# A change to a kernel

A Trainium2 kernel in raw Bass for eight cores. Each change is traced through the code before it is run; then its result is given, and at the end why.

## The inputs

From the reference program:

~~~python
D_MODEL = 2048
BATCH = 1
SEQ = 256
DEPTH = 1
NSA_HEADS = 16
NSA_KV_HEADS = 4
NSA_Q_PER_KV = NSA_HEADS // NSA_KV_HEADS
NSA_HEAD_DIM = 128
CMP_BLOCK = 32
CMP_STRIDE = 16
SLC_BLOCK = 64
SLC_TOP = 16
WINDOW = 512
Q_BLOCK = 128
ROPE_THETA = 500000.0
ROPE_DIM = NSA_HEAD_DIM // 4
SSM_D_INNER = D_MODEL
SSM_HEAD_DIM = 64
SSM_HEADS = SSM_D_INNER // SSM_HEAD_DIM
SSM_GROUPS = 4
SSM_HEADS_PER_GROUP = SSM_HEADS // SSM_GROUPS
SSM_STATE = 128
SSM_CONV = 4
SSM_CHUNK = 128
SSM_CONV_CH = SSM_D_INNER + 2 * SSM_GROUPS * SSM_STATE
PEER_HEADS = 8
PEER_N_KEYS = 128
PEER_N_EXPERTS = PEER_N_KEYS * PEER_N_KEYS
PEER_D_KEY = 256
PEER_TOPK = 16
TOKEN_BLOCK = 128
Q_COLS = NSA_HEADS * NSA_HEAD_DIM
KV_COLS = 3 * 2 * NSA_KV_HEADS * NSA_HEAD_DIM
NSA_GATE_COLS = 3 * NSA_HEADS
Z_COLS = SSM_D_INNER
XBC_COLS = SSM_CONV_CH
DT_COLS = SSM_HEADS
MERGE_COLS = 2 * D_MODEL
IN_SIZES = (Q_COLS, KV_COLS, NSA_GATE_COLS, Z_COLS, XBC_COLS, DT_COLS, MERGE_COLS)
EPS = 1e-6
~~~

The reference program's inputs, by name, type and shape, before any split over the cores:

~~~text
x: float32 [1, 256, 2048]
attn_norm: float32 [1, 2048]
w_in: float32 [1, 2048, 14416]
gate_bias: float32 [1, 2, 2048]
nsa_cmp_pos: float32 [1, 2, 32, 128]
nsa_cmp_w1: float32 [1, 2, 4096, 128]
nsa_cmp_b1: float32 [1, 2, 128]
nsa_cmp_w2: float32 [1, 2, 128, 128]
ssm_conv_w: float32 [1, 4, 3072]
ssm_conv_b: float32 [1, 3072]
ssm_dt_bias: float32 [1, 32]
ssm_a_log: float32 [1, 32]
ssm_d: float32 [1, 32]
ssm_norm: float32 [1, 2048]
w_branch_nsa: float32 [1, 2048, 2048]
w_branch_ssm: float32 [1, 2048, 2048]
w_out: float32 [1, 2048, 2048]
ffn_norm: float32 [1, 2048]
peer_w_q: float32 [1, 2048, 2048]
peer_sub_keys: float32 [1, 8, 2, 128, 128]
peer_u: float32 [1, 16384, 2048]
peer_v: float32 [1, 16384, 2048]
final_norm: float32 [2048]
~~~

## The kernel

This version passes the check below. Parts that the changes do not touch are left out, as marked.

~~~python
from contextlib import ExitStack
import numpy as np
import concourse.bass as bass
from concourse import mybir
from concourse.alu_op_type import AluOpType as ALU
ACT = mybir.ActivationFunctionType
AX = mybir.AxisListType
F32 = mybir.dt.float32
F32R = mybir.dt.float32r
U32 = mybir.dt.uint32
I32 = mybir.dt.int32
I16 = mybir.dt.int16
BF16 = mybir.dt.bfloat16
P = 128
# ... lines 15 to 17 left out
S = 256
ST = S // P
OWN = S // CORES
OWN_AT = S - OWN
J = P // OWN
COLS = D // J
EPS = 1e-6
NEG = -1e30
FLOOR = -3.0e38
HEADS, GROUPS, HD = 16, 4, 128
R = HEADS // GROUPS
SCALE = HD ** -0.5
CB, CS = 32, 16
NC = S // CS - CB // CS + 1
GN = GROUPS * NC
ROPE = HD // 4
THETA = 500000.0
SH, SHG, SPD = 32, 8, 64
CONV = 4
X_T, B_T = 16, 4
PH, NKEY, TOPK = 8, 128, 16
PASSES = PH // J
EXPERTS = PASSES * TOPK
PIECE = 2048
SLOTS = 9
# ... lines 43 to 50 stand in the diff
C_IDENT, C_ONES, C_TRI, C_SAME, C_IOTA = 0, P, 2 * P, 3 * P, 4 * P
C_END = C_IOTA + 16
T_MASK, T_CB, T_C01, T_TRI, T_QCOS, T_QSIN = 0, S, S + NC, S + 2 * NC, S + 2 * NC + ST * OWN, \
    S + 2 * NC + ST * OWN + ROPE // 2
T_END = T_QSIN + ROPE // 2
V_AN, V_CW, V_CBI, V_B1, V_POS, V_DTB, V_AL, V_D, V_W2 = 0, 16, 112, 136, 138, 202, 234, 266, 298
V_END = V_W2 + 2 * P
GIVEN = (V_END + T_END + 15) // 16 * 16
O_SN, O_FFN, O_FIN = range(3)
def stream_order():
    of = lambda kind, n=KT: [(kind, i) for i in range(n)]
    def spread_over(heavy, light):
        out, taken = [], 0
        for n, piece in enumerate(heavy):
            upto = (n + 1) * len(light) // len(heavy)
            out += [piece] + light[taken:upto]
            taken = upto
        return out
    mg0, bn = of("mg0"), of("bn")
    first = spread_over(of("cmpk", 4) + of("cmpv", 4) + of("slck", 4), of("q") + of("z")[:4]) + of("w1", 4)
    first += spread_over(of("wink", 4) + of("v", 8), of("z")[4:] + mg0[:8])
    second = spread_over(of("b", B_T) + of("x", X_T), of("c", 4) + mg0[8:] + of("mg1") + bn[:AFTER_X])
    return [("small", 0)] + first + second + bn[AFTER_X:] + of("bs") + of("wo") + of("wqa", 8) + of("wqb", 8)
STREAM = stream_order()
AT = {piece: n for n, piece in enumerate(STREAM)}
# ... lines 76 to 78 left out
LAST = {"q": 15, "z": 15, "mg0": 15, "c": 3, "mg1": 15, "bn": 15, "bs": 15, "wo": 15, "wqa": 7, "wqb": 7}
BANK_OF = {"q": 2, "z": 3, "mg0": 2, "c": 3, "mg1": 3, "bn": 2, "bs": 3, "wo": 2, "wqa": 3, "wqb": 2}
BEFORE_IN_BANK = {"mg0": "q", "c": "z", "mg1": "c", "bn": "mg0", "bs": "mg1", "wo": "bn", "wqa": "bs", "wqb": "wo"}
READ_BY = {"q": ("q_raw", 1), "z": ("z_ready", 1), "mg0": ("gate_ready", 1), "c": ("c_kept", 1), "mg1": ("gate_ready", 2),
# ... lines 83 to 85 left out
def core_tables(core):
# ... lines 87 to 96 left out
    for st in range(ST):
# ... lines 98 to 104 left out
    table[:, T_QCOS:T_QCOS + half] = np.tile(np.cos(own), (J, 1))
    table[:, T_QSIN:T_QSIN + half] = np.tile(np.sin(own), (J, 1))
    return table, key_table.astype(np.float32)
class Steps:
    def __init__(self, eng, sem):
        self.eng, self.sem, self.n = eng, sem, 0
    def mark(self, ins):
        self.n += 1
        ins.then_inc(self.sem, 1)
    def wait(self):
        self.eng.wait_ge(self.sem, self.n)
    def __call__(self, ins):
        self.mark(ins)
        self.wait()
    def apart(self, ins):
        self(ins)
        self.eng.nop(nofuse=True)
def build(nc, a):
    with ExitStack() as ctx:
        def sb(name, n, dt=F32, stack=ctx):
            return stack.enter_context(nc.sbuf_tensor(name + "_sb", [P, n], dt))
        def sem(name):
            return ctx.enter_context(nc.semaphore(name))
        with ExitStack() as as_rounded:
            ring_lo = sb("ring_lo", SLOTS * PIECE, F32R, as_rounded)
            h_hi = sb("h_hi", KT * S, F32R, as_rounded)
            w_hi = sb("w_hi", 2 * PIECE, F32R, as_rounded)
# ... lines 132 to 138 stand in the diff
        mT = sb("mT", ST * SH * OWN)
        vtok = sb("vtok", ST * 2 * 512)
        bT = kT[:, 0:B_T * S]
        conv_buf = sb("conv_buf", 2 * S)
        xs_buf = sb("xs_buf", 2 * S)
        c_T = sb("c_T", GROUPS * OWN)
        q_row, z_row, g0_row, g1_row, sq_row = (sb(n, COLS) for n in ("q_row", "z_row", "g0_row", "g1_row", "sq_row"))
        c_pre = q_row[:, 0:S]
        qT = sb("qT", 512)
        oT = qT
        late_rows = late[:, 0:4 * COLS]
        x2_row, h2_row, fT = (late[:, n * COLS:(n + 1) * COLS] for n in (4, 5, 6))
        kc, vc = sb("kc", GN), sb("vc", GROUPS * HD)
        dtT = conv_buf[:, 0:S]
        hid_row, hid = xs_buf[:, 0:P], xs_buf[:, P:P + 2 * GN]
        const, given = sb("const", C_END), sb("given", GIVEN)
        par, table = given[:, 0:V_END], given[:, V_END:V_END + T_END]
        dt_s = sb("dt_s", 64 * 9)
        key_table, blocks = sb("key_table", 2 * S), sb("blocks", P)
        stat = sb("stat", 160)
        own_x = sb("own_x", COLS)
        pick = g0_row
        id_f, id_low, weight = sb("id_f", EXPERTS), sb("id_low", EXPERTS), sb("weight", EXPERTS)
        rest, count = sb("rest", 2 * EXPERTS), sb("count", EXPERTS)
        v_rows = sb("v_rows", EXPERTS, I32)
        parts = sb("parts", PARTS * EXPERTS, BF16)
        shares = sb("shares", 4 * PARTS * OWN, BF16)
        tri_short = sb("tri_short", P, BF16)
        gate = sb("gate", 64)
        expert, last_rows = sb("expert", EXPERTS, I32), sb("last_rows", QUARTERS, I32)
        dot, act_row, choice_gate = sb("dot", EXPERTS), sb("act_row", EXPERTS), sb("choice_gate", EXPERTS)
        bank = [ctx.enter_context(nc.psum_tensor(f"bank{i}", [P, 512], F32)) for i in range(8)]
        ident, ones, tri, same = (const[:, c:c + P] for c in (C_IDENT, C_ONES, C_TRI, C_SAME))
# ... lines 172 to 176 left out
        def slot_ap(n, width=PIECE):
            at = (n % SLOTS) * PIECE
            return ring[:, at:at + width]
        bias_rows = {"mg0": g0_row[0:J, :], "mg1": g1_row[0:J, :]}
        norm_rows = late[0:J, 4 * COLS:7 * COLS]
# ... lines 182 to 193 left out
        ids_diag = [tok[:, s * 2048:(s + 1) * 2048] for s in range(PASSES)]
        ids_all = mT[:, 0:EXPERTS * P // 2].bitcast(I16)
        unread = top.bitcast(BF16)
# ... lines 197 to 199 left out
        hi_ready, lo_ready = sem("hi_ready"), sem("lo_ready")
        tile_kept = sem("tile_kept")
        v_step, a_step = sem("v_step"), sem("a_step")
        x_in = [sem(f"x_in{c}") for c in range(4)]
        E = {}
        def ev(name):
            if name not in E:
                E[name] = sem(name)
            return E[name]
        block = ctx.enter_context(nc.Block())
        def out_of(kind, i):
            return FIRST_OUT[kind] + i
        def lo_ap(n):
            at = (n % SLOTS) * PIECE
            return ring_lo[:, at:at + PIECE]
        def hi_of(m):
            return w_hi[:, (m % 2) * PIECE:(m % 2 + 1) * PIECE]
        def wait_used(eng, kind, i):
            eng.wait_ge(piece_used, AT[kind, i] + 1)
        def wait_product(eng, kind):
            wait_used(eng, kind, LAST[kind])
        def own_bank(kind):
            return bank[BANK_OF[kind]]
        gathers = [("u", e) for e in range(LEAD)]
        for e in range(EXPERTS):
# ... lines 225 to 233 stand in the diff
            return shares[:, (e % 4) * PARTS * OWN:(e % 4 + 1) * PARTS * OWN]
        def sum_ap(e):
            return bank[2 + e // 5][:, (e % 5) * PARTS * OWN:(e % 5 + 1) * PARTS * OWN]
        def gather_no(kind, e):
            return N_STREAM + gathers.index((kind, e))
        def gather_round(n):
            return (n - N_STREAM) // SLOTS + 1
        @block.sync
        def _(sp):
            for c in range(4):
                sp.dma_start(tok[:, c * 1024:(c + 1) * 1024], a["x_T"][c]).then_inc(x_in[c], 16)
            for n, (kind, i) in enumerate(STREAM):
                if n >= SLOTS:
                    sp.wait_ge(piece_used, n - SLOTS + 1)
                width = KT * SMALL if kind == "small" else PIECE
                sp.dma_start(slot_ap(n, width), a[kind][i]).then_inc(landed[n % SLOTS], 16)
            sp.wait_ge(ev("out_ready"), 1)
            sp.dma_start(a["out"], h2_row).then_inc(ev("stored"), 16)
            sp.wait_ge(ev("stored"), 16)
        @block.tensor
        def _(pe):
            def use_piece(n):
                pe.wait_ge(landed[n % SLOTS], 16 * (n // SLOTS + 1))
            def wait_bank_read(o):
                if 2 <= o < FIRST_OUT["b"] + 2:
# ... lines 259 to 295 left out
            def wait_own_bank_read(kind):
                if kind in BEFORE_IN_BANK:
                    name, count = READ_BY[BEFORE_IN_BANK[kind]]
                    pe.wait_ge(ev(name), count)
            def own_piece(n, kind, i, lhs, per=1):
# ... lines 301 to 304 left out
                for k in range(per):
                    kt = i * per + k
                    for j in range(J):
                        at = k * J * cols + j * cols
# ... lines 309 to 311 left out
            def add_bias(kind):
                pe.wait_ge(ev("bias_in"), 48)
                for j in range(J):
                    mm = pe.matmul(own_bank(kind)[j * OWN:(j + 1) * OWN, :], blocks[0:J, j * OWN:(j + 1) * OWN],
                                   bias_rows[kind], start=False, stop=True)
                mm.then_inc(ev("biased"), 1)
            def spread_norms():
# ... lines 319 to 321 left out
                for n in range(3):
                    pe.matmul(bank[(0, 1, 6)[n]][:, :], blocks[0:J, :], norm_rows[:, n * COLS:(n + 1) * COLS], start=True, stop=True)\
                      .then_inc(ev("norm_spread"), 1)
            def from_rows(x):
                return lambda kt: x[:, (kt % J) * P + (kt // J) * OWN:(kt % J) * P + (kt // J + 1) * OWN]
            def turn_rows(x, out, done, n=J):
                for i in range(n):
                    mm = pe.transpose(out[:, i * P:(i + 1) * P], x[:, i * P:(i + 1) * P], ident)
                mm.then_inc(done, 1)
# ... lines 331 to 342 left out
            def small_piece(n):
                w = slot_ap(n)
                use_piece(n)
                for k in range(KT):
                    if k % 4 == 0:
                        pe.wait_ge(ev("h_ready"), k // 4 + 1)
                    j = k % J
                    pe.matmul(bank[6][j * OWN:(j + 1) * OWN, 0:S], w[:, k * SMALL:k * SMALL + SH],
                              tok[:, k * S:(k + 1) * S], start=(k < J), stop=(k >= KT - J))
# ... lines 352 to 428 left out
            def decay_sums():
# ... lines 430 to 432 left out
                pe.matmul(bank[4][:, 96:128], ones, dta[:, 0:SH], start=True, stop=False)
                pe.matmul(bank[4][:, 96:128], tri, dta[:, SH:2 * SH], start=False, stop=True).then_inc(ev("acs_sum"), 1)
            def own_decay_sums():
                pe.wait_ge(ev("own_sums"), 1)
                pe.wait_ge(ev("gates"), 1)
                for half in range(2):
                    mm = pe.matmul(bank[5 + half][:, :], ones, own_sums[:, half * 512:(half + 1) * 512], start=True, stop=True)
# ... lines 440 to 479 left out
            def join_rows(x, out, done):
                pe.matmul(out[:, 0:1], same, x, start=True, stop=True).then_inc(done, 1)
            def turn_own_x(c):
                pe.wait_ge(x_in[c], 16)
                for q in range(KT // J):
                    at = (c * (KT // J) + q) * S
# ... lines 486 to 491 left out
            for c in range(4):
                pe.wait_ge(ev("sq_added"), c + 1)
                for k in range(2):
                    mm = pe.matmul(bank[7][:, 0:S], ones, sq_pair(c)[:, k * S:(k + 1) * S], start=(c + k == 0),
# ... lines 496 to 553 left out
                elif (kind, i) == ("x", 2):
                    c_times_b()
                if kind == "x" and i >= 2:
                    turn_x(i - 2)
                if kind in bias_rows and i == LAST[kind]:
                    add_bias(kind)
                if (kind, i) == ("bn", 10):
                    turn_x(X_T - 2)
                if (kind, i) == ("bn", 12):
                    turn_x(X_T - 1)
                    spread_norms()
            ssm_out()
            pe.wait_ge(ev("yn_ready"), 1)
            turn_rows(h2_row, bank[4], ev("yn_turned"))
            pe.wait_ge(ev("f_kept"), 1)
            for i in range(KT):
                own_piece(AT["bs", i], "bs", i, from_rows(fT))
            pe.wait_ge(ev("merged"), 1)
            turn_rows(g1_row, bank[5], ev("merged_turned"))
            pe.wait_ge(ev("f_kept"), 2)
            for i in range(KT):
                own_piece(AT["wo", i], "wo", i, from_rows(fT))
            pe.wait_ge(ev("norm_kept"), 3)
            pe.wait_ge(ev("x2_sq"), 1)
            join_rows(stat[:, 0:1], bank[6], ev("x2_sum"))
# ... lines 579 to 587 stand in the diff
                            pe.matmul(bank[(0, 1, 6, 7)[j]][:, :], same[rows, :], h2_row[rows, :], start=True, stop=True)\
                              .then_inc(ev("h_rep"), 1)
                pe.wait_ge(ev("pq_kept"), s + 1)
                turn_rows(q_row, bank[4], ev("pq_turned"), 2)
                pe.wait_ge(ev("pqT_kept"), s + 1)
                if s == 0:
                    pe.wait_ge(ev("sub_keys_in"), 16)
                else:
                    pe.wait_ge(ev("key_scores_kept"), s)
                for c in range(2):
                    for j in range(J):
                        at = ((s * J + j) * 2 + c) * NKEY
                        mm = pe.matmul(bank[5][j * OWN:(j + 1) * OWN, c * NKEY:(c + 1) * NKEY],
                                       qT[:, c * P + j * OWN:c * P + (j + 1) * OWN], sub_keys[:, at:at + NKEY],
                                       start=True, stop=True)
                mm.then_inc(ev("key_scores"), 1)
            pe.wait_ge(ev("h_rep_kept"), J)
            for j in range(J):
# ... lines 606 to 625 stand in the diff
                pe.wait_ge(gathered[n % SLOTS], 16 * gather_round(n))
                pe.wait_ge(ev("picked"), e + 1)
                by_block = slot_ap(n).rearrange("p (h q j c) -> p h j q c", h=2, q=2, j=J)
                for h in range(2):
                    for j in range(J):
# ... lines 631 to 644 stand in the diff
                pe.wait_ge(gathered[n % SLOTS], 16 * gather_round(n))
                for j in range(J):
                    at = q * QUARTER + j * P
                    mm = pe.matmul(bank[q // 2][j * OWN:(j + 1) * OWN, (q % 2) * P:(q % 2 + 1) * P],
                                   pick_ap(e), slot_ap(gather_no("v", e))[:, at:at + P],
                                   start=False, stop=(q % 2 == 1))
                mm.then_inc(ev("quarter_done"), 1)
            def join_half(h):
                pe.wait_ge(ev("x3_sq"), h + 1)
                mm = pe.matmul(bank[6][:, 0:1], same, stat[:, 80 + h:81 + h], start=(h == 0), stop=(h == 1))
                if h == 1:
                    mm.then_inc(ev("x3_sum"), 1)
            pe.wait_ge(ev("picked"), EXPERTS)
            for q in range(QUARTERS):
                last_quarter(q)
            join_half(0)
            join_half(1)
        @block.gpsimd
        def _(pool):
            pool.memset(ones, 1.0).then_inc(ev("shapes_made"), 1)
            pool.wait_ge(ev("shapes_made"), 1)
            pool.affine_select(ident, ones, pattern=[[-1, P]], compare_op=ALU.is_equal, fill=0.0, base=0,
                               channel_multiplier=1).then_inc(ev("shapes_made"), 1)
            pool.affine_select(tri, ones, pattern=[[1, P]], compare_op=ALU.is_ge, fill=0.0, base=0,
                               channel_multiplier=-1).then_inc(ev("shapes_made"), 1)
# ... lines 670 to 672 left out
            pool.dma_start(blocks[0:J, :], a["blocks"]).then_inc(ev("bias_in"), 16)
            for n, kind in enumerate(bias_rows):
                pool.dma_start(bias_rows[kind], a["row_par"][:, n * COLS:(n + 1) * COLS]).then_inc(ev("bias_in"), 16)
            for c in range(4):
                pool.wait_ge(ev("h_ready"), c + 1)
                pool.tensor_copy(h_end[:, c * 256:(c + 1) * 256].rearrange("p (k t) -> p k t", k=4),
                                 tok[:, c * 1024:(c + 1) * 1024].rearrange("p (k t) -> p k t", k=4)[:, :, S - 64:S])\
                    .then_inc(ev("h_end"), 1)
            wait_used(pool, "x", X_T - 1)
            pool.dma_start(norm_rows, a["row_par"][:, 2 * COLS:]).then_inc(ev("norms_in"), 16)
            pool.wait_ge(ev("m_ready"), ST)
            pool.dma_start(sub_keys[:, :], a["sub_keys"]).then_inc(ev("sub_keys_in"), 16)
            for m, (kind, e) in enumerate(gathers):
                n = N_STREAM + m
                if kind == "u" and e % TOPK == 0:
                    pool.wait_ge(ev("expert_ready"), e // TOPK + 1)
                if m < SLOTS:
                    pool.wait_ge(piece_used, n - SLOTS + 1)
                else:
                    last_kind, last = gathers[m - SLOTS]
                    pool.wait_ge(ev("u_used" if last_kind == "u" else "v_used"), last + 1)
                if (kind, e) == ("v", EXPERTS - 1):
                    pool.wait_ge(ev("last_rows_ready"), 1)
                    for q in range(QUARTERS):
                        if q > 0:
                            last_kind, last = gathers[m + q - SLOTS]
                            pool.wait_ge(ev("u_used" if last_kind == "u" else "v_used"), last + 1)
                        pool.indirect_dma_start(slot_ap(n)[:, q * QUARTER:(q + 1) * QUARTER], None,
# ... lines 701 to 708 stand in the diff
                        .then_inc(gathered[n % SLOTS], 16)
                else:
                    pool.indirect_dma_start(slot_ap(n), None, a["peer_" + kind],
                                            bass.IndirectOffsetOnAxis(ap=expert[:, e:e + 1], axis=0))\
                        .then_inc(gathered[n % SLOTS], 16)
        @block.scalar
        def _(act):
            st = Steps(act, a_step)
            act.dma_start(given[:, :], a["given"]).then_inc(ev("given_in"), 16)
            def copy(out, x):
                return act.activation(out, x, ACT.Copy)
            def root(src, count):
                act.wait_ge(ev(src), count)
                act.activation(stat[:, 2:3], stat[:, 1:2], ACT.Sqrt).then_inc(ev(src + "_root"), 1)
            for c in range(4):
                act.wait_ge(x_in[c], 16)
                act.activation(kT[:, c * 1024:(c + 1) * 1024], tok[:, c * 1024:(c + 1) * 1024], ACT.Square)\
                   .then_inc(ev("sq_ready"), 1)
            act.dma_start(key_table[0:ROPE, :], a["key_table"]).then_inc(ev("key_table_in"), 16)
            act.wait_ge(ev("x_var"), 1)
            act.activation(mT[:, S:2 * S], mT[:, 0:S], ACT.Sqrt).then_inc(ev("x_root"), 1)
            def split_hi(m):
                n = AT[HEAVY[m]]
                act.wait_ge(landed[n % SLOTS], 16 * (n // SLOTS + 1))
                if m >= 2:
                    wait_used(act, *HEAVY[m - 2])
                copy(hi_of(m), slot_ap(n)).then_inc(hi_ready, 1)
            split_hi(0)
            for c in range(4):
                act.wait_ge(ev("h_ready"), c + 1)
                copy(h_hi[:, c * 1024:(c + 1) * 1024], tok[:, c * 1024:(c + 1) * 1024]).then_inc(ev("h_hi"), 1)
            act.wait_ge(ev("own_x_turned"), 4)
            copy(own_x[:, :], bank[4][:, :]).then_inc(ev("own_x_kept"), 1)
            def keep_dt():
                wait_used(act, "small", 0)
                copy(dtT[:, :], bank[6][:, 0:S]).then_inc(ev("dt_kept"), 1)
                act.activation(gate[:, 0:12], bank[5][:, 0:12], ACT.Sigmoid).then_inc(ev("gates"), 1)
            def keep_tile(kind, i):
# ... lines 747 to 750 left out
                copy(kT[:, at:at + S], bank[out_of(kind, i) % 2][:, 0:S]).then_inc(tile_kept, 1)
            def keep_values(b):
                wait_used(act, "v", 4 * b + 3)
                for t in range(ST):
                    copy(vtok[:, (b * ST + t) * 512:(b * ST + t + 1) * 512], bank[t][:, :]).then_inc(tile_kept, 1)
# ... lines 756 to 766 left out
            def keep_x(i):
                act.wait_ge(ev("x_turned"), i + 1)
                copy(tok[:, :].rearrange("p (s f) -> p s f", s=ST)[:, :, i * P:(i + 1) * P],
                     bank[4 + i % 2][:, 0:S].rearrange("p (s f) -> p s f", s=ST)).then_inc(ev("x_kept"), 1)
            def exp_scores(g):
                act.wait_ge(ev("scored"), g + 1)
                for b in range(2):
                    part = probs[g % 2][:, b * S:(b + 1) * S]
                    act.activation(part, part, ACT.Exp, bias=stat[:, 16 + g * 2 + b:17 + g * 2 + b],
                                   accum_out=stat[:, 32 + g * 2 + b:33 + g * 2 + b]).then_inc(ev("exps"), 1)
            def keep_probs(g):
# ... lines 778 to 780 left out
                copy(probs_T[g % 2], bank[6][:, :]).then_inc(ev("probs_kept"), 1)
# ... lines 782 to 784 left out
            def keep_norms():
                for n in range(3):
                    act.wait_ge(ev("norm_spread"), n + 1)
                    copy(own_par(n), bank[(0, 1, 6)[n]][:, :]).then_inc(ev("norm_kept"), 1)
            for n, (kind, i) in enumerate(STREAM[:AT["bs", 0]]):
# ... lines 790 to 803 left out
                elif (kind, i) == ("q", 15):
                    wait_product(act, "q")
                    copy(q_row[:, :], own_bank("q")[:, :]).then_inc(ev("q_raw"), 1)
# ... lines 807 to 809 left out
                elif (kind, i) == ("c", 3):
                    wait_product(act, "c")
                    copy(c_pre[:, :], own_bank("c")[:, 0:S]).then_inc(ev("c_kept"), 1)
# ... lines 813 to 816 left out
                elif (kind, i) == ("wink", 0):
                    wait_used(act, "w1", 3)
                    act.wait_ge(ev("hid_cleared"), 1)
                    for c in range(2):
                        rows = slice(c * 64, c * 64 + GN)
                        copy(hid_row[rows, :], bank[7][rows, 0:P]).then_inc(ev("hid_kept"), 1)
# ... lines 823 to 831 left out
                elif (kind, i) == ("v", 0):
                    act.wait_ge(ev("kc_done"), 1)
                    copy(kc[:, :], bank[7][:, 0:GN]).then_inc(ev("kc_kept"), 1)
                    act.wait_ge(ev("vc_done"), 1)
                    copy(vc[0:NC, :], bank[6][0:NC, :]).then_inc(ev("vc_kept"), 1)
                elif (kind, i) == ("mg0", 15):
                    gate_of("mg0", g0_row[:, :], 1)
                elif (kind, i) == ("v", 7):
                    act.wait_ge(ev("cmp_scored"), 1)
                    for g in range(GROUPS):
                        part = cmp_probs[:, g * NC:(g + 1) * NC]
                        act.activation(part, part, ACT.Exp, bias=stat[:, 48 + g:49 + g],
                                       accum_out=stat[:, 56 + g:57 + g]).then_inc(ev("cmp_exps"), 1)
                    exp_scores(0)
                elif (kind, i) == ("b", 0):
                    exp_scores(1)
                    act.wait_ge(ev("cmp_turned"), 1)
                    copy(cmp_probs_T[0:NC, :], bank[6][0:NC, :]).then_inc(ev("cmp_probs_kept"), 1)
# ... lines 850 to 859 left out
                elif (kind, i) == ("x", 2):
                    act.wait_ge(ev("attended"), GROUPS)
                    copy(oT[:, :], bank[7][:, :]).then_inc(ev("o_kept"), 1)
                    act.wait_ge(ev("c_conv"), 1)
                    act.activation(c_T[:, :], c_T[:, :], ACT.Silu).then_inc(ev("c_silu"), 1)
                elif (kind, i) == ("bn", 2):
                    gate_of("mg1", g1_row[:, :], 2)
                elif (kind, i) == ("bn", 10):
                    silu_x(X_T - 1)
                    keep_x(X_T - 3)
                elif (kind, i) == ("bn", 11):
                    keep_x(X_T - 2)
                elif (kind, i) == ("bn", 13):
                    keep_x(X_T - 1)
                    keep_norms()
            root("y_var", 1)
            act.wait_ge(ev("yn_turned"), 1)
            copy(fT, bank[4][:, :]).then_inc(ev("f_kept"), 1)
            act.wait_ge(ev("merged_turned"), 1)
            wait_product(act, "bs")
            copy(fT, bank[5][:, :]).then_inc(ev("f_kept"), 1)
            root("x2_var", 1)
            act.wait_ge(ev("h2_turned"), 1)
            wait_product(act, "wo")
            copy(fT, bank[4][:, :]).then_inc(ev("f_kept"), 1)
# ... lines 885 to 890 stand in the diff
                act.wait_ge(ev("pq_turned"), s + 1)
                if s == 1:
                    act.wait_ge(ev("key_scores"), s)
                copy(qT[:, 0:2 * P], bank[4][:, 0:2 * P]).then_inc(ev("pqT_kept"), 1)
# ... lines 895 to 900 stand in the diff
            def weight_parts(e):
                part = lambda n: parts[:, e * PARTS + n:e * PARTS + n + 1]
                left = [weight[:, e:e + 1], rest[:, 2 * e:2 * e + 1], rest[:, 2 * e + 1:2 * e + 2]]
                act.wait_ge(ev("acted"), e + 1)
                act.wait_ge(ev("gates_kept"), e // TOPK + 1)
                st(act.activation(left[0], act_row[:, e:e + 1], ACT.Copy, scale=choice_gate[:, e:e + 1]))
                for n in range(PARTS - 1):
# ... lines 908 to 940 stand in the diff
                act.activation(sq_row[:, h * S:(h + 1) * S], bank[h][:, 0:S], ACT.Square,
                               accum_out=stat[:, 80 + h:81 + h]).then_inc(ev("x3_sq"), 1)
            root("x3_var", 1)
        @block.vector
        def _(v):
            st = Steps(v, v_step)
            def inverse_root(var, root, tmp, out):
                st(v.reciprocal(out, root))
                st(v.tensor_tensor(tmp, out, out, ALU.mult))
                st(v.tensor_tensor(tmp, tmp, var, ALU.mult))
                st(v.tensor_scalar(tmp, tmp, -0.5, 1.5, ALU.mult, ALU.add))
                st(v.tensor_tensor(out, out, tmp, ALU.mult))
            def row_rstd(total, n, name):
                v.tensor_scalar(stat[:, 1:2], total, 1.0 / n, EPS, ALU.mult, ALU.add).then_inc(ev(name), 1)
                v.wait_ge(ev(name), 1)
                v.wait_ge(ev(name + "_root"), 1)
                inverse_root(stat[:, 1:2], stat[:, 2:3], stat[:, 3:4], stat[:, 4:5])
            v.memset(hid_row[:, :], 0.0).then_inc(ev("hid_cleared"), 1)
            v.wait_ge(ev("shapes_made"), 2)
            st(v.tensor_reduce(same[:, 0:OWN], ident.rearrange("p (j t) -> p t j", j=J), AX.X, ALU.add))
            v.tensor_copy(same[:, OWN:P].rearrange("p (j t) -> p j t", j=J - 1),
                          same[:, 0:OWN].unsqueeze(1).broadcast_to([P, J - 1, OWN])).then_inc(ev("same_made"), 1)
            for c in range(4):
                v.wait_ge(ev("sq_ready"), c + 1)
# ... lines 965 to 1239 left out
            st(v.tensor_tensor_reduce(out=sq_row[:, :], in0=z_row[:, :], in1=z_row[:, :], scale=1.0, scalar=0.0,
                                      op0=ALU.mult, op1=ALU.add, accum_out=stat[:, 0:1]))
# ... lines 1242 to 1254 left out
            v.tensor_tensor_reduce(out=sq_row[:, :], in0=x2_row, in1=x2_row, scale=1.0, scalar=0.0,
                                   op0=ALU.mult, op1=ALU.add, accum_out=stat[:, 0:1]).then_inc(ev("x2_sq"), 1)
# ... lines 1257 to 1306 left out
            def experts_of(s):
                both = ((paf, eq, key0), (pbf, eq2, key1))
                for place_, e, _ in both:
                    st.mark(v.tensor_tensor(mat(e), rows(place_), cols(iota16), ALU.is_equal))
                st.wait()
                for c, (_, e, _) in enumerate(both):
                    st.mark(v.tensor_tensor(mat(e), mat(e), cols(sif[:, c * 16:(c + 1) * 16]), ALU.mult))
                st.wait()
                for _, e, key in both:
                    st.mark(v.tensor_reduce(key, mat(e), AX.X, ALU.add))
                st.wait()
                v.scalar_tensor_tensor(expert[:, s * TOPK:(s + 1) * TOPK], key0, float(NKEY), key1, ALU.mult, ALU.add)\
                 .then_inc(ev("expert_ready"), 1)
                st(v.scalar_tensor_tensor(id_f[:, s * TOPK:(s + 1) * TOPK], key0, float(NKEY), key1, ALU.mult, ALU.add))
                if s == PASSES - 1:
                    st(v.scalar_tensor_tensor(total, key0[:, TOPK - 1:TOPK], float(NKEY), key1[:, TOPK - 1:TOPK],
                                              ALU.mult, ALU.add))
                    for q in range(QUARTERS):
                        ins = v.tensor_scalar(last_rows[:, q:q + 1], total, float(QUARTERS), float(q), ALU.mult, ALU.add)
                    ins.then_inc(ev("last_rows_ready"), 1)
                g = choice_gate[:, s * TOPK:(s + 1) * TOPK]
                v.tensor_scalar(g, best, best[:, 0:1], None, ALU.subtract).then_inc(ev("choice_in"), 1)
                v.wait_ge(ev("choice_exp"), s + 1)
                st(v.tensor_reduce(total, g, AX.X, ALU.add))
                st(v.reciprocal(total, total))
                v.tensor_scalar(g, g, total, None, ALU.mult).then_inc(ev("gates_kept"), 1)
                v.wait_ge(ev("gates_kept"), s + 1)
            def diag_of_ids(s):
                ids = id_f[:, s * TOPK:(s + 1) * TOPK]
                st.mark(v.tensor_scalar(id_low[:, s * TOPK:(s + 1) * TOPK], ids, float(NKEY * NKEY), None, ALU.subtract))
                v.tensor_tensor(ids_diag[s].rearrange("p (k q) -> p k q", k=TOPK),
# ... lines 1338 to 1367 stand in the diff
                v.scalar_tensor_tensor(pick_ap(e), count[:, e:e + 1].broadcast_to([P, OWN]), 1.0, pick_ap(e),
                                       ALU.is_equal, ALU.mult).then_inc(ev("picked"), 1)
            def choose(s):
                best_keys(s)
                best_pairs()
                experts_of(s)
            def u_dot(e):
                n = gather_no("u", e)
                v.wait_ge(gathered[n % SLOTS], 16 * gather_round(n))
                v.tensor_tensor_reduce(out=slot_ap(n), in0=slot_ap(n), in1=h_rep, scale=1.0, scalar=0.0,
# ... lines 1378 to 1384 stand in the diff
            choose(0)
# ... lines 1386 to 1412 stand in the diff
                v.wait_ge(ev("x3_sq"), h + 1)
                st.mark(v.tensor_tensor(x2_row[:, h * S:(h + 1) * S], bank[h][:, 0:S], own_par(O_FIN)[:, h * S:(h + 1) * S],
                                        ALU.mult))
            v.wait_ge(ev("x3_sum"), 1)
            v.tensor_scalar(stat[:, 1:2], bank[6][:, 0:1], 1.0 / D, EPS, ALU.mult, ALU.add).then_inc(ev("x3_var"), 1)
            v.wait_ge(ev("x3_var"), 1)
            v.wait_ge(ev("x3_var_root"), 1)
            var, y, tmp = stat[:, 1:2], stat[:, 4:5], stat[:, 3:4]
            st(v.reciprocal(y, stat[:, 2:3]))
            st(v.scalar_tensor_tensor(tmp, y, var, y, ALU.mult, ALU.mult))
            st(v.tensor_scalar(tmp, tmp, -0.5, 1.5, ALU.mult, ALU.add))
            v.tensor_scalar(h2_row, x2_row, y, tmp, ALU.mult, ALU.mult).then_inc(ev("out_ready"), 1)
def feature_tiles(w):
    return w.reshape(KT, P, -1, P).transpose(2, 1, 0, 3).reshape(-1, P, KT * P)
def row_tiles(w, per):
    return w.reshape(KT // per, per, P, -1).transpose(0, 2, 1, 3).reshape(KT // per, P, -1)
def columns(x):
    return x.reshape(-1, P).T
def spread(x):
    return np.broadcast_to(x, (P, x.shape[-1]))
def lay_out(x, attn_norm, w_in, gate_bias, nsa_cmp_pos, nsa_cmp_w1, nsa_cmp_b1, nsa_cmp_w2, ssm_conv_w, ssm_conv_b,
            ssm_dt_bias, ssm_a_log, ssm_d, ssm_norm, w_branch_nsa, w_branch_ssm, w_out, ffn_norm, peer_w_q,
            peer_sub_keys, peer_u, peer_v, final_norm):
    at = np.cumsum([0, HEADS * HD, 6 * GROUPS * HD, 3 * HEADS, D, (X_T + 2 * B_T) * P, SH, 2 * D])
# ... lines 1437 to 1445 left out
    shared = {
# ... lines 1447 to 1450 left out
        "w1": nsa_cmp_w1[0].reshape(2, 4, 8, P, P).transpose(1, 3, 2, 0, 4).reshape(4, P, PIECE),
# ... lines 1452 to 1455 left out
        "wqa": row_tiles(peer_w_q[0][:, 0:D // 2], 2), "wqb": row_tiles(peer_w_q[0][:, D // 2:], 2),
        "peer_u": peer_u[0],
        "peer_v": peer_v[0].reshape(-1, J, QUARTERS, P).transpose(0, 2, 1, 3).reshape(-1, D),
        "sub_keys": peer_sub_keys[0].transpose(3, 0, 1, 2).reshape(P, 2 * PH * NKEY),
        "blocks": (np.arange(J)[:, None] == np.arange(P)[None, :] // OWN).astype(np.float32),
        "row_par": np.concatenate([p.reshape(J, COLS) for p in (gate_bias[0, 0], gate_bias[0, 1], ssm_norm[0], ffn_norm[0],
# ... lines 1462 to 1465 left out
    for core in range(CORES):
# ... lines 1467 to 1473 left out
def kernel(**inputs):
# ... lines 1475 to 1485 left out
    out = [r.results[c]["out"].reshape(J, OWN, COLS).transpose(1, 0, 2).reshape(OWN, D) for c in range(CORES)]
    return np.ascontiguousarray(np.concatenate(out))[None]
~~~

## The check

Each version is built for the chip and then run in the instruction-level simulator with its race detector on. The run must end, and the outputs must be finite and agree with the reference within bounds. A version can fail by a data race, a semaphore race, a deadlock, NaN or inf, wrong values, a read of memory that it has not written, or a refusal by the build. The simulator fills memory that was never written with NaN and refuses most reads of bytes that still belong to an earlier tile.

## Change 1, to the kernel above

~~~diff
--- before.py
+++ after.py
@@ -43,8 +43,9 @@
 SMALL = SH + 3 * HEADS
 QUARTERS, QUARTER = 4, 512
 SHARED = EXPERTS - 2
-LEAD = 16
-AHEAD = 12
+PLAIN = 5
+LEAD = 8
+EQUALS = 4
 PICKS = 16
 PARTS = 3
 AFTER_X = 10
@@ -132,7 +133,7 @@
             h_lo = sb("h_lo", KT * S, F32R, as_rounded)
         ring = sb("ring", SLOTS * PIECE)
         late = sb("late", KT * S)
-        equal = [sb(f"equal{n}", 4 * PIECE, BF16) for n in range(2)]
+        equal = [sb(f"equal{n}", 2 * PIECE, BF16) for n in range(EQUALS)]
         h_end = sb("h_end", KT * 64)
         tok = sb("tok", ST * D)
         kT = sb("kT", KT * S)
@@ -225,9 +226,6 @@
             gathers.append(("v", e))
             if e + LEAD < EXPERTS:
                 gathers.append(("u", e + LEAD))
-        def dots_at(e):
-            done = lambda e: min(9 + 2 * e, e + AHEAD + 1, EXPERTS)
-            return range(done(e - 1) if e > 0 else 9, done(e))
         def pick_ap(e):
             return pick[:, (e % PICKS) * OWN:(e % PICKS + 1) * OWN]
         def share_ap(e):
@@ -579,9 +577,20 @@
             pe.wait_ge(ev("h2_ready"), 1)
             turn_rows(h2_row, bank[4], ev("h2_turned"))
             pe.wait_ge(ev("f_kept"), 3)
+            def spread_ids(p):
+                pe.wait_ge(ev("ids_diag"), p + 1)
+                pe.wait_ge(ev("h_rep_kept"), J)
+                for c in range(4):
+                    n = p * 4 + c
+                    if n >= 2:
+                        pe.wait_ge(ev("ids_kept"), n - 1)
+                    pe.matmul(bank[6 + n % 2][:, :], ones, ids_diag[p][:, c * 512:(c + 1) * 512], start=True, stop=True)\
+                      .then_inc(ev("ids_spread"), 1)
             for s, kind in enumerate(("wqa", "wqb")):
                 for i in range(8):
                     own_piece(AT[kind, i], kind, i, from_rows(fT), per=2)
+                    if (kind, i) == ("wqb", 5):
+                        spread_ids(0)
                     if (kind, i) == ("wqa", 3):
                         for j in range(J):
                             rows = slice(j * OWN, (j + 1) * OWN)
@@ -606,20 +615,12 @@
                 for h in range(2):
                     pe.matmul(bank[h][j * OWN:(j + 1) * OWN, 0:S], ident[:, j * OWN:(j + 1) * OWN],
                               x2_row[:, h * S:(h + 1) * S], start=True, stop=False)
-            def spread_ids(p):
-                pe.wait_ge(ev("ids_diag"), p + 1)
-                for c in range(4):
-                    n = p * 4 + c
-                    if n >= 2:
-                        pe.wait_ge(ev("ids_kept"), n - 1)
-                    pe.matmul(bank[6 + n % 2][:, :], ones, ids_diag[p][:, c * 512:(c + 1) * 512], start=True, stop=True)\
-                      .then_inc(ev("ids_spread"), 1)
             def push(e):
-                pe.wait_ge(ev("equal_made"), e + 1)
-                pe.wait_ge(ev("shares_made"), e + 1)
+                pe.wait_ge(ev("equal_made"), e - PLAIN + 1)
+                pe.wait_ge(ev("shares_made"), e - PLAIN + 1)
                 for later in range(e, SHARED):
-                    mm = pe.matmul(sum_ap(later), equal[e % 2][:, (later - e) * P:(later - e + 1) * P], share_ap(e),
-                                   start=(e == 0 and later % 5 == 0), stop=True, skip_group_check=True)
+                    mm = pe.matmul(sum_ap(later), equal[e % EQUALS][:, (later - e) * P:(later - e + 1) * P], share_ap(e),
+                                   start=(e == PLAIN and later % 5 == 0), stop=True, skip_group_check=True)
                 mm.then_inc(ev("pushed"), 1)
             def add_rows(e):
                 n = gather_no("v", e)
@@ -631,14 +632,19 @@
                         mm = pe.matmul(bank[h][j * OWN:(j + 1) * OWN, 0:S].rearrange("p (q c) -> p q c", q=2),
                                        pick_ap(e), by_block[:, h, j], start=False, stop=False)
                 mm.then_inc(ev("v_used"), 1)
-            spread_ids(0)
+            add_rows(0)
             spread_ids(1)
-            push(0)
-            push(1)
-            for e in range(EXPERTS - 1):
+            add_rows(1)
+            add_rows(2)
+            push(PLAIN)
+            add_rows(3)
+            push(PLAIN + 1)
+            add_rows(4)
+            push(PLAIN + 2)
+            for e in range(PLAIN, EXPERTS - 1):
+                if e + 3 < SHARED:
+                    push(e + 3)
                 add_rows(e)
-                if e + 2 < SHARED:
-                    push(e + 2)
             def last_quarter(q):
                 e = EXPERTS - 1
                 n = gather_no("v", e) + q
@@ -701,8 +707,8 @@
                                                 a["peer_v"].rearrange("e (q c) -> (e q) c", q=QUARTERS),
                                                 bass.IndirectOffsetOnAxis(ap=last_rows[:, q:q + 1], axis=0))\
                             .then_inc(gathered[(n + q) % SLOTS], 16)
-                elif kind == "v" and e < SHARED:
-                    pool.wait_ge(ev("v_rows_ready"), e + 1)
+                elif kind == "v" and PLAIN <= e < SHARED:
+                    pool.wait_ge(ev("v_rows_ready"), e - PLAIN + 1)
                     pool.indirect_dma_start(slot_ap(n), None, a["peer_v"],
                                             bass.IndirectOffsetOnAxis(ap=v_rows[:, e:e + 1], axis=0),
                                             bounds_check=NKEY * NKEY - 1, oob_is_err=False)\
@@ -885,6 +891,11 @@
             for j in range(J):
                 act.wait_ge(ev("h_rep"), j + 1)
                 copy(h_rep[:, j * COLS:(j + 1) * COLS], bank[(0, 1, 6, 7)[j]][:, :]).then_inc(ev("h_rep_kept"), 1)
+            def keep_ids(p):
+                for c in range(4):
+                    n = p * 4 + c
+                    act.wait_ge(ev("ids_spread"), n + 1)
+                    copy(ids_all[:, n * 512:(n + 1) * 512], bank[6 + n % 2][:, :]).then_inc(ev("ids_kept"), 1)
             for s, kind in enumerate(("wqa", "wqb")):
                 wait_product(act, kind)
                 copy(q_row[:, 0:2 * P], own_bank(kind)[:, 0:2 * P]).then_inc(ev("pq_kept"), 1)
@@ -895,6 +906,7 @@
                 if s == 0:
                     act.wait_ge(ev("choice_in"), 1)
                     act.activation(choice_gate[:, 0:TOPK], choice_gate[:, 0:TOPK], ACT.Exp).then_inc(ev("choice_exp"), 1)
+                    keep_ids(0)
             def act_of(e):
                 act.wait_ge(ev("u_used"), e + 1)
                 act.activation(act_row[:, e:e + 1], dot[:, e:e + 1], ACT.Gelu).then_inc(ev("acted"), 1)
@@ -908,33 +920,26 @@
                     st(copy(part(n), left[n]))
                     st(act.activation(left[n + 1], part(n), ACT.Identity, bias=left[n], scale=-1.0))
                 copy(part(PARTS - 1), left[PARTS - 1]).then_inc(ev("parts_ready"), 1)
-            def keep_ids(p):
-                for c in range(4):
-                    n = p * 4 + c
-                    act.wait_ge(ev("ids_spread"), n + 1)
-                    copy(ids_all[:, n * 512:(n + 1) * 512], bank[6 + n % 2][:, :]).then_inc(ev("ids_kept"), 1)
             def count_equal(e):
-                act.wait_ge(ev("equal_made"), e + 1)
+                act.wait_ge(ev("equal_made"), e - PLAIN + 1)
                 n = (SHARED - e) * P
-                act.activation(unread[:, 0:n], equal[e % 2][:, 0:n], ACT.Copy, accum_out=count[:, e:e + 1])\
+                act.activation(unread[:, 0:n], equal[e % EQUALS][:, 0:n], ACT.Copy, accum_out=count[:, e:e + 1])\
                    .then_inc(ev("counted"), 1)
             def weigh(e):
                 act_of(e)
-                if e < SHARED:
+                if PLAIN <= e < SHARED:
                     weight_parts(e)
-            for e in range(5):
+            for e in range(4):
                 weigh(e)
             act.wait_ge(ev("choice_in"), 2)
             act.activation(choice_gate[:, TOPK:2 * TOPK], choice_gate[:, TOPK:2 * TOPK], ACT.Exp)\
                .then_inc(ev("choice_exp"), 1)
-            keep_ids(0)
             keep_ids(1)
-            for e in range(5, 9):
+            for e in range(4, PLAIN + 2):
                 weigh(e)
-            for e in range(SHARED):
-                for u in dots_at(e):
-                    weigh(u)
+            for e in range(PLAIN, SHARED):
                 count_equal(e)
+                weigh(e + 2)
             act.activation(stat[:, 5:6], ones[:, 0:1], ACT.Sqrt)
             for h in range(2):
                 act.wait_ge(ev("quarter_done"), 2 * h + 2)
@@ -1338,30 +1343,30 @@
                                 ident.unsqueeze(1).broadcast_to([P, TOPK, P]), ids.unsqueeze(2).broadcast_to([P, TOPK, P]),
                                 ALU.mult).then_inc(ev("ids_diag"), 1)
             def compare(e):
-                if e == 0:
+                if e == PLAIN:
                     v.wait_ge(ev("ids_kept"), 4 * PASSES)
-                if e >= 2:
-                    v.wait_ge(ev("pushed"), e - 1)
-                    v.wait_ge(ev("counted"), e - 1)
+                if e >= PLAIN + EQUALS:
+                    v.wait_ge(ev("pushed"), e - PLAIN - EQUALS + 1)
+                    v.wait_ge(ev("counted"), e - PLAIN - EQUALS + 1)
                 n = (SHARED - e) * P
-                st(v.tensor_scalar(equal[e % 2][:, 0:n], ids_all[:, e * P:e * P + n], id_f[:, e:e + 1], None, ALU.is_equal))
-                v.tensor_tensor(equal[e % 2][:, 0:P], equal[e % 2][:, 0:P], tri_short[:, :], ALU.mult)\
+                st(v.tensor_scalar(equal[e % EQUALS][:, 0:n], ids_all[:, e * P:e * P + n], id_f[:, e:e + 1], None, ALU.is_equal))
+                v.tensor_tensor(equal[e % EQUALS][:, 0:P], equal[e % EQUALS][:, 0:P], tri_short[:, :], ALU.mult)\
                  .then_inc(ev("equal_made"), 1)
             def row_or_none(e):
-                v.wait_ge(ev("counted"), e + 1)
+                v.wait_ge(ev("counted"), e - PLAIN + 1)
                 v.scalar_tensor_tensor(v_rows[:, e:e + 1], count[:, e:e + 1], float(NKEY * NKEY), id_low[:, e:e + 1],
                                        ALU.mult, ALU.add).then_inc(ev("v_rows_ready"), 1)
             def share_out(e):
-                v.wait_ge(ev("parts_ready"), e + 1)
-                if e >= 4:
-                    v.wait_ge(ev("pushed"), e - 3)
+                v.wait_ge(ev("parts_ready"), e - PLAIN + 1)
+                if e >= PLAIN + 4:
+                    v.wait_ge(ev("pushed"), e - PLAIN - 3)
                 part = parts[:, e * PARTS:(e + 1) * PARTS]
                 v.tensor_tensor(share_ap(e).rearrange("p (n t) -> p n t", n=PARTS),
                                 same[:, 0:OWN].unsqueeze(1).broadcast_to([P, PARTS, OWN]),
                                 part.unsqueeze(2).broadcast_to([P, PARTS, OWN]), ALU.mult).then_inc(ev("shares_made"), 1)
             def pick_sum(e):
-                v.wait_ge(ev("pushed"), e + 1)
-                v.wait_ge(ev("counted"), e + 1)
+                v.wait_ge(ev("pushed"), e - PLAIN + 1)
+                v.wait_ge(ev("counted"), e - PLAIN + 1)
                 if e >= PICKS:
                     v.wait_ge(ev("v_used"), e - PICKS + 1)
                 st(v.tensor_reduce(pick_ap(e), sum_ap(e).rearrange("p (n t) -> p t n", n=PARTS), AX.X, ALU.add))
@@ -1378,7 +1383,8 @@
                                        op0=ALU.mult, op1=ALU.add, accum_out=dot[:, e:e + 1]).then_inc(ev("u_used"), 1)
             def pick_own(e):
                 v.wait_ge(ev("acted"), e + 1)
-                v.wait_ge(ev("v_used"), e - PICKS + 1)
+                if e >= PICKS:
+                    v.wait_ge(ev("v_used"), e - PICKS + 1)
                 v.tensor_scalar(pick_ap(e), same[:, 0:OWN], act_row[:, e:e + 1],
                                 choice_gate[:, e:e + 1], ALU.mult, ALU.mult).then_inc(ev("picked"), 1)
             st.mark(v.tensor_copy(tri_short[:, :], tri))
@@ -1386,27 +1392,30 @@
             diag_of_ids(0)
             v.wait_ge(ev("h_rep_kept"), J)
             u_dot(0)
+            u_dot(1)
+            pick_own(0)
             best_keys(1)
-            u_dot(1)
             u_dot(2)
+            pick_own(1)
             best_pairs()
             u_dot(3)
-            u_dot(4)
+            pick_own(2)
             experts_of(1)
             diag_of_ids(1)
-            for e in range(5, 9):
-                u_dot(e)
-            for e in range(SHARED):
-                for u in dots_at(e):
-                    u_dot(u)
-                if e > 0:
-                    row_or_none(e - 1)
+            u_dot(4)
+            pick_own(3)
+            u_dot(5)
+            pick_own(4)
+            u_dot(6)
+            for e in range(PLAIN, SHARED):
                 compare(e)
-                if e > 0:
-                    pick_sum(e - 1)
+                u_dot(e + 2)
                 share_out(e)
-            row_or_none(SHARED - 1)
-            pick_sum(SHARED - 1)
+                if e >= PLAIN + 3:
+                    pick_sum(e - 3)
+                row_or_none(e)
+            for e in range(SHARED - 3, SHARED):
+                pick_sum(e)
             for e in range(SHARED, EXPERTS):
                 pick_own(e)
             for h in range(2):
~~~

### Trace

1. Hunks in the diff's order.
- Constants: `LEAD` 16→8, `AHEAD` removed, `PLAIN = 5`, `EQUALS = 4`.
- `equal`: two buffers of 8192 bf16 become four of 4096.
- `dots_at` is removed.
- PE: `spread_ids` moves up; pass 0 is called after wqb piece 5 (banks 6 and 7).
- PE: `push` is offset by `PLAIN`; `add_rows(0..4)` is interleaved with `push(5..7)`; in the loop `push(e+3)` comes before `add_rows(e)`.
- Pool: the filtered v gather applies only for 5..29.
- Act: `keep_ids(0)` moves into s=0; `weigh` and `count_equal` are reordered.
- DVE: counts are offset, `pick_own` serves 0..4, and `pick_sum` runs three experts late.

2. Space. `equal` was 2·8192·2 = 32768 bytes and is now 4·4096·2 = 32768. The largest use is n = (30-5)·128 = 3200 ≤ 4096. The dtypes are unchanged. Whether a left-out line views the old width cannot be told. The printed uses close.

3. Gathers. With `LEAD` 8 the list is u0..u7, v0, u8, v1, u9, and so on. For e ≤ 24 v e is at 8+2e, and u e (e ≥ 8) at 2e-7. v24 is at 56 and v31 at 63. Each m ≥ 9 waits for the use of gather m-9.
- First trips: u8 (9) waits u0 and u12 (17) waits v0. v5 (18) waits u8 and `v_rows_ready` 1.
- Middle: `u_dot(e+2)` needs gather 2e-3, which waits v(e-10).
- Last: v31's quarters wait gathers 54, 55, 56 and 57.
One use precedes each refill, so the counts `16 * gather_round(n)` remain unambiguous.

4. Can the early `spread_ids(0)` hang? PE waits `ids_diag` 1. That comes from `choose(0)`, which needs the s=0 key scores that PE has already issued, and `choice_exp` 1 from Act. Act then runs `keep_ids(0)`, which waits `ids_spread` 1..4. PE gives 1 and 2 freely, then waits `ids_kept` 1 and 2. Act's s=1 copies follow. No cycle appears. Banks 6 and 7 last held `h_rep`, and `pe.wait_ge(ev("h_rep_kept"), J)` covers them. wqb accumulates in bank 2.

5. `keep_ids(0)` writes mT, and `pick_own(0..2)` writes g0_row, before pass 1's choosing ends. Do its scratch buffers lie there? The lines that place them are left out, so nothing is concluded.

6. Act and DVE start. Act weighs 0..3, waits `choice_in` 2, takes the exp, runs `keep_ids(1)`, then weighs 4..6. DVE runs `u_dot(3)`, `pick_own(2)` (acted 3), then `experts_of(1)`, whose `choice_exp` Act can supply. PE reaches `spread_ids(1)` after `add_rows(0)`, which needs picked 1 and v0; both come early. `pick_own(4)` waits acted 5, which follows `keep_ids(1)`. This ends without a cycle.

7. Steady loop. At e=5 DVE runs `compare(5)`, `u_dot(7)`, `share_out(5)` (parts 1) and `row_or_none(5)` (counted 1). At e=8 it adds `pick_sum(5)`. At e=9 `compare(9)` waits pushed 1 and counted 1, which free equal[1]. For e=17 both waits are 9, covering experts 5..13, as e%4 requires. `share_out(e)` waits pushed e-8, also matching four shares. PE's `push(e-3)` is preceded by `add_rows(e-7)`, which needs `pick_sum(e-7)`, already done. At e=29 `u_dot(31)` waits v19. The tail picks are 27, 28, 29, then `pick_own(30)` and `pick_own(31)`. PE's last push is 29 at loop e=26. Every count is reached.

8. PSUM initialisation. Experts 5..29 use banks 3..7. `start=(e == PLAIN and later % 5 == 0)` sets start at 5, 10, 15, 20 and 25, once per bank on its first write; later columns find cleared bits and overwrite, as the Trainium skill's PSUM page describes. `push(5)` waits `equal_made` 1, which follows `ids_kept` 8, so the ids have left banks 6 and 7.

9. Values. Experts 0..4 take a plain row gather and an own pick. The equality sums start at 5 for sums, counts and rows alike. `v_rows` = count·16384 + id - 16384 is valid only for count 1, and the pick is zeroed otherwise. The result stays consistent.

10. Does anything keep PE out of a bank that `pick_sum` reads? Formerly the order was `compare(e)`, `pick_sum(e-1)`, `share_out(e)`. `push(e)` waited for shares e, so the preceding reduction, completed by `st(...)`, was finished before PE wrote again. Now e=8 runs `share_out(8)` and then `pick_sum(5)`.
- The read is `sum_ap(5)`, bank[3] columns 0..95, after pushed 1 and counted 1.
- `push(8)` waits `equal_made` 4 and `shares_made` 4. Both are signalled before `pick_sum(5)` begins. Its first output is `sum_ap(8)`, bank[3] columns 288..383, on all 128 partitions.
- PE reaches `push(8)` after `push(7)`. `add_rows(5)`, which waits picked 6 and would order it, stands after `push(8)`.

11. Is there another wait? `pushed` 1 covers only `push(5)`, so `push(6)` and `push(7)`, also writing bank 3, may still run. `add_rows(4)` waits picked 5, that is `pick_own(4)`, before `pick_sum(5)`. The equal and share reuse waits make DVE wait on PE, never PE on this read. Nothing orders the TensorE writes and the VectorE read of bank 3.

12. The bytes are disjoint: columns 0..95 against 96 and up. The Trainium skill's PSUM page says a TensorE write and a VectorE read in one bank and quadrant at once raise a collision even at disjoint columns, and the read returns wrong data. The pattern repeats: at e=9 `pick_sum(6)` reads bank 3 while `push(9)` writes it; at e=13 `pick_sum(10)` and `push(13)` share bank 4.

13. Weighing. Slots, counts, semaphores, start flags and values close; the left-out scratch placement stays open. The one fault found is the unordered use of one PSUM bank by PE and DVE, first at `pick_sum(5)` against `push(6..8)`. The missing order holds on every schedule, since `shares_made` now precedes the reduction. The remaining doubt is whether the detector judges banks or only bytes. The forecast is a PSUM bank conflict reported as a data race.

Verdict before the run: it fails with a data race (chance of passing: 34 in 100).

### Result

The version failed with a data race.

~~~text
PsumBankConflict: PSUM bank conflict (core 0): DVE READ(bank3) and the earlier PE WRITE(bank3) both use PSUM bank 3, partitions 0-31, and nothing orders them: the earlier instruction is PE instruction #3027 and engine DVE is only synchronized with PE instructions through #2984.
Prior Instruction I-3854 :  PE Matmult out=[dt.float32@bank3_set+384:[[512, 128], [1, 96]]] in=[dt.bfloat16@shares_sb_set+288:[[384, 128], [1, 96]], dt.bfloat16@equal3_sb_set+256:[[4096, 128], [1, 128]]] start_tensor_calc=False stop_tensor_calc=True tile_size=(128, 128) tile_position=(0, 0) 
Current Instruction I-6468 : DVE TensorReduce wait:S[counted]>=1 out=[dt.float32@g0_row_sb_set+160:[[512, 128], [1, 32]]] in=[dt.float32@bank3_set:[[512, 128], [1, 32], [32, 3]]] op=AluOpType.add axis=AxisListType.X  update:S[v_step]++1
~~~

## Trying a fix

Step 11 found it: `pick_sum(5)`, I-6468, reads bank3 ordered only through PE #2984, `push(5)`'s last matmul. I-3854, PE #3027, is `push(7)`'s third, `sum_ap(9)` from `equal3`. The reduction must wait for every released push and precede the next `share_out`, also for the later groups.

~~~diff
--- before.py
+++ after.py
@@ -1366,5 +1366,5 @@
                                 part.unsqueeze(2).broadcast_to([P, PARTS, OWN]), ALU.mult).then_inc(ev("shares_made"), 1)
             def pick_sum(e):
-                v.wait_ge(ev("pushed"), e - PLAIN + 1)
+                v.wait_ge(ev("pushed"), min(e + 3, SHARED) - PLAIN)
                 v.wait_ge(ev("counted"), e - PLAIN + 1)
                 if e >= PICKS:
@@ -1411,7 +1411,7 @@
                 compare(e)
                 u_dot(e + 2)
-                share_out(e)
                 if e >= PLAIN + 3:
                     pick_sum(e - 3)
+                share_out(e)
                 row_or_none(e)
             for e in range(SHARED - 3, SHARED):
~~~

At iteration e, `pick_sum(e - 3)` now waits for pushes through e-1, and its completed reduction precedes `shares_made` for e, so `push(e)` cannot overlap it. The tail waits for all 25 pushes. The new deadlock risk looks closed: `push(e - 1)` needs at most `add_rows(e - 5)`, or `add_rows(4)` at e=8, whose pick and gather are already released. A fault hidden behind the first, in the later gathers or the tail, remains the main doubt. Chance of passing: 88 in 100.

The patched version passed the check.

The pass confirms that the order closes the reported conflict and that the run ends; nothing ran on a chip. The patch cures the fault and keeps the three-expert lag. It gives up overlap between `push(e)` and `pick_sum(e - 3)`, and at group ends it orders more than the bank rule needs: `pick_sum(9)` waits for pushes 10 and 11, and `push(12)` waits for it, though all three pushes skip bank 3. The wait and the move were not tested apart. The printed code shows no other place to mend.

## Why change 1 failed

The Trainium skill's PSUM page sets the rule by bank and 32-partition quadrant, so disjoint columns do not help. Before the change `pick_sum(e - 1)` waited for `pushed` e, which covered every push released so far, and finished, through `st(...)`, before `share_out(e)`, on which `push(e)` waits. The change lost both orders: `pick_sum(5)` waits for `pushed` 1 while pushes 6 and 7 are already released, and `share_out(8)` releases `push(8)` before it. A chip would be harmed whenever the two accesses overlap: that page reports a collision error and mostly wrong reads.

The trace in hindsight. Steps 10 to 12 decided it and hold. Step 10 opened with `push(8)`; step 11 added `push(6)` and `push(7)`, so the reported pair was named. The result settles step 13's doubt: the detector judges banks, not only bytes. Step 5 rested on left-out scratch lines and step 2 on left-out views; the patched version touches neither and passes, so no fault was reported there.

To carry over. When a change moves a PSUM read by VectorE after a signal that releases more TensorE writes, check that every write to the bank and quadrants that it reads, at any column, is ordered before or after the read; a wait on the count of the one write that it needs does not cover the others already released.
